# A change to a kernel

A Trainium2 kernel in raw Bass. Each change is traced through the code before it is run; then its result is given, and at the end why.

## The inputs

From the reference program:

~~~python
D_MODEL = 2048
BATCH = 1
SEQ = 512
DEPTH = 1
GRID_W = 64
CTX_LEN = 256
MIX_WIDTH = D_MODEL
N_DIR = 2
LRU_WIDTH = MIX_WIDTH // 2
LRU_HEADS = 16
LRU_HEAD_DIM = LRU_WIDTH // LRU_HEADS
CONV_WIDTH = 4
LRU_C = 8.0
RWKV_WIDTH = MIX_WIDTH - LRU_WIDTH
RWKV_HEAD_DIM = 64
RWKV_HEADS = RWKV_WIDTH // RWKV_HEAD_DIM
DECAY_LORA = 64
AAA_LORA = 64
GATE_LORA = 160
RWKV_COLS = 3 * RWKV_WIDTH + N_DIR * DECAY_LORA + N_DIR * AAA_LORA + GATE_LORA
IN_COLS = 2 * LRU_WIDTH + RWKV_COLS
PEER_HEADS = 8
PEER_N_KEYS = 128
PEER_N_EXPERTS = PEER_N_KEYS * PEER_N_KEYS
PEER_D_QUERY = 256
PEER_TOPK = 16
PEER_BLOCK = 128
ALPHA = (2.0 * DEPTH) ** 0.25
BETA = (8.0 * DEPTH) ** -0.25
LN_EPS = 1e-5
GN_EPS = 64e-5
kernel_name = 'hybrid_rglru_rwkv7_peer_dit_trunk'
~~~

The reference program's inputs, by name, type and shape:

~~~text
x: float32 [1, 512, 2048]
c: float32 [1, 2048]
ctx: float32 [1, 256, 2048]
c_ctx: float32 [2048]
ada_w: float32 [1, 2048, 12288]
ada_b: float32 [1, 12288]
w_in: float32 [1, 2048, 5536]
lru_conv_w: float32 [1, 4, 1024]
lru_conv_b: float32 [1, 1024]
lru_wa: float32 [1, 2, 16, 64, 64]
lru_ba: float32 [1, 2, 1024]
lru_wx: float32 [1, 2, 16, 64, 64]
lru_bx: float32 [1, 2, 1024]
lru_lambda: float32 [1, 2, 1024]
rwkv_mu: float32 [1, 2, 3488]
rwkv_w0: float32 [1, 2, 1024]
rwkv_w2: float32 [1, 2, 64, 1024]
rwkv_a0: float32 [1, 2, 1024]
rwkv_a2: float32 [1, 2, 64, 1024]
rwkv_g2: float32 [1, 160, 1024]
rwkv_k_k: float32 [1, 1024]
rwkv_k_a: float32 [1, 1024]
rwkv_r_k: float32 [1, 16, 64]
rwkv_gn_g: float32 [1, 1024]
rwkv_gn_b: float32 [1, 1024]
w_out: float32 [1, 2048, 2048]
ln1_g: float32 [1, 2048]
ln1_b: float32 [1, 2048]
peer_wq: float32 [1, 2048, 2048]
peer_subkeys: float32 [1, 8, 2, 128, 128]
peer_u: float32 [1, 16384, 2048]
peer_v: float32 [1, 16384, 2048]
ln2_g: float32 [1, 2048]
ln2_b: float32 [1, 2048]
~~~

## The kernel

This version passes the check below. Parts that the changes do not touch are left out, as marked.

~~~python
from contextlib import ExitStack
import numpy as np
import concourse.bass as bass
from concourse import mybir
FP32 = mybir.dt.float32
FP32R = mybir.dt.float32r
BF16 = mybir.dt.bfloat16
U32 = mybir.dt.uint32
ALU = mybir.AluOpType
ACT = mybir.ActivationFunctionType
AX = mybir.AxisListType.X
P = 128
D = 2048
KT = D // P
LAT, CTX = 512, 256
LAT0 = CTX + 1
TW = LAT0 + LAT
LRU = 1024
LT = LRU // P
# ... lines 20 to 25 left out
HD = 64
HEADS = 16
C = 128
PEER_HEADS, NK, TOPK = 8, 128, 16
HP = 2 * PEER_HEADS
GROUP = 8
DU = 256
# ... lines 33 to 38 left out
AW = 4
class Env:
# ... lines 41 to 48 left out
def modulation(nc, e, a):
    with ExitStack() as ctx:
# ... lines 51 to 54 left out
        acc = [ctx.enter_context(nc.psum_tensor(f"ada_acc{b}", [P, AW, 2], FP32)) for b in range(2)]
        cond_loaded, bias_loaded, act_ready, used, evicted, const_loaded = sems(
            nc, ctx, "cond_loaded", "adab_loaded", "cond_act_ready", "ada_w_used", "ada_evicted", "const_loaded")
        loaded = sems(nc, ctx, "ada_w0_loaded", "ada_w1_loaded")
        n_loads = MOD_TILES // AW
        with nc.Block() as block:
            @block.sync
            def _(sp):
                sp.dma_start(cond[:], a["cond"]).then_inc(cond_loaded, 16)
                for b in range(2):
                    sp.dma_start(w[b][:], a["ada_w"][b]).then_inc(loaded[b], 16)
                with sp.Fori(0, n_loads // 2 - 1) as i:
                    for b in range(2):
                        sp.wait_ge(used, 2 * i + b + 1)
                        sp.dma_start(w[b][:], a["ada_w"][bass.ds(2 * i + b + 2, 1)].rearrange("o p j n -> p (o j) n")
                                     ).then_inc(loaded[b], 16)
# ... lines 71 to 79 left out
            def _(pe):
                pe.wait_ge(act_ready, 1)
                with pe.Fori(0, n_loads // 2) as i:
                    for b in range(2):
                        pe.wait_ge(loaded[b], 16 * i + 16)
                        pe.wait_ge(evicted, 2 * i + b + 1)
                        for j in range(AW):
                            for k in range(KT):
                                last = nc.tensor.matmul(acc[b][:, j, :], w[b][:, j, k * P:(k + 1) * P], cond_act[:, k, :],
                                                        start=(k == 0), stop=(k == KT - 1))
                        last.then_inc(used, 1)
            @block.vector
            def _(dve):
                dve.sem_inc(evicted, 2)
                dve.wait_ge(bias_loaded, 16)
                with dve.Fori(0, n_loads // 2) as i:
                    for b in range(2):
                        dve.wait_ge(used, 2 * i + b + 1)
                        t = bass.ds((2 * i + b) * AW, AW)
                        nc.vector.tensor_tensor(e.mod[:, t, :], acc[b][:], e.bias[:, t, :], ALU.add).then_inc(evicted, 1)
def projection(nc, name, weights, first, count, rhs_hi, rhs_lo, spans, evict_vector, evict_bufs, store, prologue=None):
    with ExitStack() as ctx:
        sb = lambda n, s, d=FP32: ctx.enter_context(nc.sbuf_tensor(name + n, s, d))
        raw = [sb(f"raw{b}", [P, KT * P]) for b in range(2)]
        hi = [sb(f"hi{b}", [P, KT * P], FP32R) for b in range(2)]
        lo = [sb(f"lo{b}", [P, KT * P], FP32R) for b in range(2)]
        acc = [[ctx.enter_context(nc.psum_tensor(f"{name}acc{b}{s}", [P, w], FP32)) for s, (_, w, _) in enumerate(spans)]
               for b in range(2)]
        hi_done, lo_done, products, landed, evicted = sems(
            nc, ctx, name + "hi_done", name + "lo_done", name + "products", name + "landed", name + "evicted")
        loaded = sems(nc, ctx, name + "loaded0", name + "loaded1")
        stored, output_free = sems(nc, ctx, name + "stored", name + "output_free")
        assert count % 2 == 0
        with nc.Block() as block:
            @block.sync
# ... lines 115 to 151 stand in the diff
                with pe.Fori(0, count // 2) as i:
                    for b in range(2):
                        pe.wait_ge(lo_done, 2 * i + b + 1)
                        pe.wait_ge(landed, 2 * i + b + 1)
                        for k in range(KT):
                            ks = slice(k * P, (k + 1) * P)
                            for n, (wt, x) in enumerate(((hi, rhs_hi), (hi, rhs_lo), (lo, rhs_hi))):
                                for s, (c0, w, _) in enumerate(spans):
                                    last = nc.tensor.matmul(acc[b][s][:], wt[b][:, ks], x[:, k, c0:c0 + w],
                                                            start=(k == 0 and n == 0), stop=(k == KT - 1 and n == 2))
                        last.then_inc(products, 1)
            @block.gpsimd
            def _(pool):
                if store is not None:
                    pool.sem_inc(output_free, 2)
                    with pool.Fori(0, count // 2) as i:
                        for b in range(2):
                            pool.wait_ge(evicted, 2 * i + b + 3)
                            store(pool, 2 * i + b, b).then_inc(stored, 16)
                            pool.wait_ge(stored, 32 * i + 16 * b + 16)
                            pool.sem_inc(output_free, 1)
def modulated_input(nc, e, a, x_hi, x_lo):
    with ExitStack() as ctx:
# ... lines 175 to 180 left out
        tables_loaded, one_plus, posed, modded, hi_done, lo_done = sems(
            nc, ctx, "pos_loaded", "scale_ready", "posed", "modded", "x_hi_done", "x_lo_done")
        loaded = sems(nc, ctx, "x0_loaded", "x1_loaded")
        sc1 = e.one_plus_scale
        with nc.Block() as block:
            @block.sync
            def _(sp):
                sp.dma_start(rows[:], a["pos_rows"]).then_inc(tables_loaded, 16)
                sp.dma_start(cols[:], a["pos_cols"]).then_inc(tables_loaded, 16)
                for k in range(KT):
# ... lines 191 to 193 left out
                    sp.dma_start(xc[b][:], a["ctx"][k]).then_inc(loaded[b], 16)
                    sp.dma_start(xl[b][:], a["x"][k]).then_inc(loaded[b], 16)
            @block.vector
            def _(dve):
# ... lines 198 to 201 left out
                for k in range(KT):
                    b = k % 2
                    dve.wait_ge(loaded[b], 32 * (k // 2 + 1))
# ... lines 205 to 209 left out
                    if k >= 2:
                        dve.wait_ge(lo_done, k - 1)
# ... lines 212 to 214 left out
                    dve.wait_ge(hi_done, k + 1)
                    nc.vector.tensor_tensor(x_lo[:, k, 0:CTX], hc[b][:], x_hi[:, k, 0:CTX].bitcast(FP32), ALU.subtract)
                    nc.vector.tensor_tensor(x_lo[:, k, CTX:], hl[b][:], x_hi[:, k, CTX:].bitcast(FP32), ALU.subtract
                                            ).then_inc(lo_done, 1)
            @block.scalar
            def _(act):
                for k in range(KT):
                    b = k % 2
                    act.wait_ge(modded, k + 1)
                    nc.scalar.activation(x_hi[:, k, 0:CTX], hc[b][:], ACT.Copy)
                    nc.scalar.activation(x_hi[:, k, CTX:], hl[b][:], ACT.Copy).then_inc(hi_done, 1)
def in_projection(nc, e, a):
    with ExitStack() as ctx:
# ... lines 228 to 233 left out
        diff, half = sb("p_diff", [P, TW]), sb("p_half", [P, TW])
# ... lines 235 to 248 left out
        for tag, first, count, lat_only in (("pb_", 0, BOTH_TILES, False), ("pl_", BOTH_TILES, LAT_TILES, True)):
# ... lines 250 to 253 left out
            def shift(dve, unit, b, first=first, step=step, cols=cols, prev=prev, cur=cur, nxt=nxt):
                at = bass.ds(unit + first, 1)
                m = landing[b]
                n = unit * 3
                nc.vector.tensor_tensor(diff[:, cols], m[:, prev], m[:, cur], ALU.subtract).then_inc(step, 1)
# ... lines 259 to 262 left out
                nc.vector.tensor_tensor(diff[:, cols], m[:, nxt], m[:, cur], ALU.subtract).then_inc(step, 1)
# ... lines 264 to 266 left out
            def store(eng, unit, b, first=first, cols=cols):
                dst = e.p_dram[bass.ds(unit + first, 1)].rearrange("o p n -> p (o n)")
                return eng.dma_start(dst[:, cols], mixed[b][:, cols])
            spans = [(CTX, LAT, LAT0 + 1)] if lat_only else [(CTX, LAT, LAT0 + 1), (0, CTX, 1)]
            projection(nc, tag, a["w_in"], first, count, x_hi, x_lo, spans, shift, landing, store)
# ... lines 272 to 274 left out
X_SEGS = ((0, CTX), (XL, LAT))
class Chain:
    def __init__(self, engine, sem, base=0):
        self.engine, self.sem, self.base, self.n = engine, sem, base, 0
# ... lines 279 to 284 left out
def rglru(nc, e, a):
    with ExitStack() as ctx:
# ... lines 287 to 295 left out
        acc = [[[ctx.enter_context(nc.psum_tensor(f"lru_acc{b}{g}{s}", [P, n], FP32)) for s, (_, n) in enumerate(X_SEGS)]
# ... lines 297 to 302 left out
        with nc.Block() as block:
# ... lines 304 to 385 left out
            def _(act):
# ... lines 387 to 390 left out
                for d in range(2):
                    if d:
                        act.wait_ge(scanned, d)
                    for j in range(LT):
                        n = d * LT + j
                        act.wait_ge(gates, n + 1)
                        for g, (dst, bias) in enumerate(((gate_a, 5 + d), (gate_x, 7 + d))):
                            for s, (c0, w_) in enumerate(X_SEGS):
                                ins = nc.scalar.activation(dst[:, j, c0:c0 + w_], acc[n % 2][g][s][:], ACT.Sigmoid,
# ... lines 400 to 415 left out
            def _(pe):
                pe.wait_ge(w_loaded, 64)
                for d in range(2):
                    for j in range(LT):
# ... lines 420 to 423 left out
                        for g in range(2):
                            for s, (c0, w_) in enumerate(X_SEGS):
                                last = nc.tensor.matmul(acc[n % 2][g][s][:], w[g][:, d * LT + j, :], xc[:, j, c0:c0 + w_],
                                                        start=True, stop=True)
                        last.then_inc(gates, 1)
LEVELS = 7
PAIRS = HEADS // 2
BANKS = 8
BANK = 512
def slot(p, s):
    return (p // 2) * 4 + s * 2 + p % 2
def chunk_fills(lat):
    fills = [(("zw", h), "act") for h in range(2)] + [(("za", h), "act") for h in range(2)]
    fills += [(("norm", h), "dve") for h in range(2)]
    if lat:
        fills += [(("bonus", h), "dve") for h in range(2)]
    fills += [((t, h), "act") for t in ("bT", "kT", "vT") for h in range(2)]
    fills += [((m, q, s), "dve") for q in range(4) for m in ("Mb", "Mk") for s in range(2)]
    for level in range(1, LEVELS + 1):
        fills += [(("X", level, q), "dve") for q in range(4)]
        for q in range(4):
            if 1 < level < LEVELS:
                fills.append((("T", level, q), "act"))
            fills.append((("Tt", level, q), "act"))
    fills += [(("rhs", h), "act") for h in range(2)] + [(("U", h), "act") for h in range(2)]
# ... lines 449 to 468 stand in the diff
        sb = lambda n, s, d=FP32: ctx.enter_context(nc.sbuf_tensor("rw_" + n, s, d))
        y_acc, bonus = sb("y_acc", [P, PAIRS, LAT]), sb("bonus_acc", [P, PAIRS, LAT])
        ident, ones = sb("ident", [P, P]), sb("head_ones", [P, P])
        vec = sb("vec", [P, 9, PAIRS])
        with ExitStack() as inner:
            rwkv_scan(nc, e, a, ctx, inner, y_acc, bonus, ident, ones, vec)
        rwkv_out(nc, e, a, y_acc, bonus, ones, vec)
def rwkv_scan(nc, e, a, ctx, inner, y_acc, bonus, ident, ones, vec):
# ... lines 477 to 483 left out
    level_mask = sb("level_mask", [P, 2, LEVELS, C])
# ... lines 485 to 488 left out
    sq, rk = w_ex, w_r
# ... lines 490 to 493 left out
    Mb, Mk = sb("Mb", [P, HEADS, 2, C]), sb("Mk", [P, HEADS, 2, C])
    X, T, Tt = (sb(n, [P, HEADS, C]) for n in ("X", "T", "Tt"))
    rhs, U = sb("rhs", [P, LRU]), sb("U", [P, LRU])
    S, S_mid, S_sum = (sb(n, [P, PAIRS, HD]) for n in ("S", "S_mid", "S_sum"))
    banks = [inner.enter_context(nc.psum_tensor(f"rw_bank{b}", [P, BANK], FP32)) for b in range(BANKS)]
    (const_loaded, raw_loaded, tanh_done, sq_ready, norm_ready, rsqrt_ready, rk_ready, cum_ready, weights_ready, tilde_ready,
     state_ready, filled_act, filled_dve, act_read, dve_read, v_step, raw_free, a_step, bonus_done) = sems(
# ... lines 501 to 507 stand in the diff
        def __iter__(self):
            n, act, dve, v, loads, n_lat = 0, 0, 0, 0, 0, 0
            for d in range(2):
# ... lines 511 to 518 stand in the diff
    def token(d, lat, count, i):
        return i * -C + (count - 1) * C if d else i * C
    with nc.Block() as block:
        @block.sync
        def _(sp):
            consts = [(ident, a["ident"]), (ones, a["rwkv_ones"]), (vec, a["rwkv_vec"]), (w2, a["rwkv_w2"]), (a2, a["rwkv_a2"]),
# ... lines 525 to 527 left out
            for d, lat, count, base in Loops():
                with sp.Fori(0, count) as i:
                    first = sp.snap(token(d, lat, count, i) + (LAT0 if lat else 0))
                    sp.wait_ge(raw_free, base["n"] + i + 1)
                    at = bass.ds(first, C)
                    for dst, tile in ((k, K0), (v, V0)) + (((r, R0),) if lat else ()):
                        sp.dma_start(dst[:], e.p_dram[tile:tile + LT].rearrange("t p n -> p t n")[:, :, at]).then_inc(raw_loaded, 16)
                    sp.dma_start(lora[:], e.p_dram[LORA0:LORA0 + 2].rearrange("t p n -> p t n")[:, :, at]).then_inc(raw_loaded, 16)
        @block.scalar
# ... lines 537 to 549 stand in the diff
                        for h in range(2):
                            src = read((kind, h))
                            for q in range(4):
                                p = 4 * h + q
                                ins = nc.scalar.activation(dst[:, p, :], src[:, q * C:(q + 1) * C], ACT.Sigmoid,
                                                           bias=vec[:, row + d, p:p + 1])
                            ins.then_inc(act_read, 1)
# ... lines 557 to 565 left out
                    for kind, dst in (("bT", BT), ("kT", KTT), ("vT", VT)):
                        for h in range(2):
                            nc.scalar.activation(dst[:, h * BANK:(h + 1) * BANK], read((kind, h))[:], ACT.Copy).then_inc(act_read, 1)
                    for level in range(1, LEVELS + 1):
                        for q in range(4):
                            if 1 < level < LEVELS:
                                nc.scalar.activation(T[:, 4 * q:4 * q + 4, :].rearrange("p h n -> p (h n)"), read(("T", level, q))[:],
                                                     ACT.Copy).then_inc(act_read, 1)
                            nc.scalar.activation(Tt[:, 4 * q:4 * q + 4, :].rearrange("p h n -> p (h n)"), read(("Tt", level, q))[:],
                                                 ACT.Copy).then_inc(act_read, 1)
                    for s in range(2):
                        nc.scalar.activation(rhs[:].rearrange("p (q s n) -> p q s n", s=2, n=HD)[:, :, s, :],
                                             read(("rhs", s))[:].rearrange("p (q n) -> p q n", n=HD), ACT.Copy).then_inc(act_read, 1)
                    for h in range(2):
                        nc.scalar.activation(U[:, h * BANK:(h + 1) * BANK], read(("U", h))[:], ACT.Copy).then_inc(act_read, 1)
        @block.vector
        def _(dve):
            dve.sem_inc(dve_read, 1)
            dve.sem_inc(raw_free, 1)
            dve.wait_ge(const_loaded, 16 * 7)
            nc.vector.tensor_copy(ident_b[:], ident[:])
            nc.vector.memset(restart[:], 1.0).then_inc(v_step, 1)
            dve.wait_ge(v_step, 1)
            nc.vector.memset(restart[:, :, 0:1], 0.0)
# ... lines 590 to 596 stand in the diff
                with dve.Fori(0, count) as i:
                    n = base["n"] + i
# ... lines 599 to 608 stand in the diff
                    act_has_read(("zw", 1))
                    flat = lambda t: t[:].rearrange("p h n -> p (h n)")
                    flip = slice(None, None, -1) if d else slice(None)
                    c.ordered(nc.vector.tensor_tensor_scan(flat(cum)[:, flip], flat(restart), flat(sg)[:, flip], 0.0, ALU.mult, ALU.add))
                    m = C // 2 if d else C // 2 - 1
                    c.ordered(nc.vector.tensor_copy(mid[:], cum[:, :, m]))
                    c.ordered(nc.vector.tensor_tensor(cum[:], cum[:], bcast(mid, C), ALU.subtract))
                    act_has_read(("za", 1))
                    c.ordered(nc.vector.scalar_tensor_tensor(out=kd[:], in0=rate[:], scalar=1.0, in1=bcast(vec[:, 5, :], C),
                                                             op0=ALU.subtract, op1=ALU.mult))
                    c.ordered(nc.vector.scalar_tensor_tensor(out=kd[:], in0=kd[:], scalar=1.0, in1=k[:], op0=ALU.add, op1=ALU.mult))
                    if lat:
                        c.ordered(nc.vector.tensor_tensor(rk[:], r[:], kd[:], ALU.mult))
                        nc.vector.tensor_tensor(rk[:], rk[:], bcast(vec[:, 6, :], C), ALU.mult).then_inc(rk_ready, 1)
                    for h in range(2):
# ... lines 624 to 637 stand in the diff
                    c.ordered(nc.vector.tensor_tensor(kraw[:], kraw[:], nrm[:], ALU.mult))
                    c.ordered(nc.vector.tensor_tensor(rate[:], rate[:], kraw[:], ALU.mult))
                    dve.wait_ge(weights_ready, n + 1)
                    nc.vector.scalar_tensor_tensor(out=AR[:, :, 0, :], in0=kraw[:], scalar=-1.0, in1=w_ex[:], op0=ALU.mult, op1=ALU.mult)
                    nc.vector.tensor_tensor(Bt[:], rate[:], w_inv[:], ALU.mult)
                    if lat:
# ... lines 644 to 646 left out
                    nc.vector.tensor_tensor(S_mid[:], S[:], bcast(w_mid, HD), ALU.mult).then_inc(state_ready, 1)
                    act_has_read(("vT", 1))
                    dve.sem_inc(raw_free, 1)
                    for q in range(4):
                        for m_, dst in (("Mb", Mb), ("Mk", Mk)):
                            for s in range(2):
                                src = read((m_, q, s))
                                at = slice(4 * q + 2 * s, 4 * q + 2 * s + 2)
                                if lat:
                                    mask = tri[:, d, None, :, :].to_broadcast([P, 2, 2, C])
                                    nc.vector.tensor_tensor(dst[:, at, :, :], src[:].rearrange("p (h m n) -> p h m n", h=2, m=2),
                                                            mask, ALU.mult).then_inc(dve_read, 1)
                                else:
                                    mask = tri[:, d, 0, None, :].to_broadcast([P, 2, C])
                                    nc.vector.tensor_tensor(dst[:, at, 0, :], src[:, 0:2 * C].rearrange("p (h n) -> p h n", h=2),
                                                            mask, ALU.mult).then_inc(dve_read, 1)
                    for level in range(1, LEVELS + 1):
                        for q in range(4):
                            mask = level_mask[:, d, level - 1, None, :].to_broadcast([P, 4, C])
                            nc.vector.tensor_tensor((X if level > 1 else T)[:, 4 * q:4 * q + 4, :],
                                                    read(("X", level, q))[:].rearrange("p (h n) -> p h n", h=4), mask, ALU.mult
                                                    ).then_inc(dve_read, 1)
                    if lat:
                        for h in range(2):
                            half = slice(4 * h, 4 * h + 4)
                            src = read(("Y", h))[:].rearrange("p (h n) -> p h n", n=C)
                            if d:
                                ins = nc.vector.tensor_tensor(y_acc[:, half, tok], y_acc[:, half, tok], src, ALU.add)
                            else:
                                ins = nc.vector.tensor_copy(y_acc[:, half, tok], src)
# ... lines 677 to 683 stand in the diff
        @block.tensor
# ... lines 685 to 707 stand in the diff
                        for h in range(2):
                            out = fill((kind, h))
# ... lines 710 to 733 stand in the diff
                                half = slice(s * HD, (s + 1) * HD)
                                for pp in range(2):
# ... lines 736 to 802 stand in the diff
        gd, g2 = sb("gd", [P, 2, LAT]), sb("g2", [P, 2, LRU])
        yc, sq, rstd = ([sb(f"{n}{b}", [P, LAT]) for b in range(2)] for n in ("yc", "sq", "rstd"))
        eps = sb("eps", [P, 1])
        psum = lambda n: [ctx.enter_context(nc.psum_tensor(f"ro_{n}{b}", [P, LAT], FP32)) for b in range(2)]
        mean, var, gate = psum("mean"), psum("var"), psum("gate")
        loaded, gd_ready, eps_ready, summed, centred, squared, var_done, rstd_done, gate_done, finished, stored, a_step, v_step = sems(
# ... lines 809 to 811 left out
        with nc.Block() as block:
            @block.sync
            def _(sp):
                sp.dma_start(gd[:], e.p_dram[GD0:GD0 + 2].rearrange("t p n -> p t n")[:, :, LAT0:]).then_inc(loaded, 16)
                sp.dma_start(g2[:], a["rwkv_g2"]).then_inc(loaded, 16)
# ... lines 817 to 820 left out
            def _(pe):
                for p in range(PAIRS):
# ... lines 823 to 825 left out
                    nc.tensor.matmul(mean[b][:], ones[:], y_acc[:, p, :], start=True, stop=True).then_inc(summed, 1)
# ... lines 827 to 832 left out
                    nc.tensor.matmul(var[b][:], ones[:], sq[b][:], start=True, stop=True).then_inc(var_done, 1)
            @block.scalar
            def _(act):
                act.wait_ge(loaded, 32)
# ... lines 837 to 845 left out
            def _(dve):
                nc.vector.memset(eps[:], GN_EPS).then_inc(eps_ready, 1)
                c = Chain(dve, v_step)
                for p in range(PAIRS):
# ... lines 850 to 853 left out
                    nc.vector.tensor_tensor(sq[b][:], yc[b][:], yc[b][:], ALU.mult).then_inc(squared, 1)
# ... lines 855 to 857 left out
                    c.ordered(nc.vector.tensor_tensor(yc[b][:], yc[b][:], bonus[:, p, :], ALU.add))
                    dve.wait_ge(gate_done, p + 1)
                    nc.vector.tensor_tensor(y, yc[b][:], gate[b][:], ALU.mult).then_inc(finished, 1)
def residual_input(nc, e, a, z, hi, lo):
    with ExitStack() as ctx:
# ... lines 863 to 865 left out
        x_loaded, hi_done, lo_done, posed, scaled = sems(nc, ctx, "ri_x_loaded", "ri_hi_done", "ri_lo_done", "ri_posed", "ri_scaled")
        loaded = sems(nc, ctx, "ri_merged0_loaded", "ri_merged1_loaded")
        with nc.Block() as block:
            @block.sync
            def _(sp):
# ... lines 871 to 873 left out
                for q in range(4):
                    if q >= 2:
                        sp.wait_ge(hi_done, q - 1)
                        sp.wait_ge(lo_done, q - 1)
                    sp.dma_start(merged[q % 2][:], e.merged_dram[4 * q:4 * q + 4].rearrange("t p n -> p t n")).then_inc(loaded[q % 2], 16)
            @block.scalar
            def _(act):
                for q in range(4):
                    act.wait_ge(loaded[q % 2], 16 * (q // 2 + 1))
                    nc.scalar.activation(hi[:, 4 * q:4 * q + 4, :], merged[q % 2][:], ACT.Copy).then_inc(hi_done, 1)
            @block.vector
            def _(dve):
                for q in range(4):
                    dve.wait_ge(hi_done, q + 1)
                    at = slice(4 * q, 4 * q + 4)
                    nc.vector.tensor_tensor(lo[:, at, :], merged[q % 2][:], hi[:, at, :].bitcast(FP32), ALU.subtract).then_inc(lo_done, 1)
# ... lines 890 to 899 left out
def layer_norm(nc, a, name, z, gain, bias, finish):
    with ExitStack() as ctx:
# ... lines 902 to 904 left out
        sq = [sb(f"sq{b}", [P, LAT]) for b in range(2)]
# ... lines 906 to 911 left out
        with nc.Block() as block:
# ... lines 913 to 918 left out
            def _(pe):
# ... lines 920 to 923 left out
                for k in range(KT):
                    pe.wait_ge(squared, k + 1)
                    nc.tensor.matmul(var[:], mean_of[:], sq[k % 2][:], start=(k == 0), stop=(k == KT - 1)).then_inc(sq_used, 1)
# ... lines 927 to 960 left out
def out_projection(nc, e, a):
    with ExitStack() as ctx:
        sb = lambda n, s, d=FP32: ctx.enter_context(nc.sbuf_tensor(n, s, d))
        z = sb("z1", [P, KT, LAT])
        with ExitStack() as inner:
            hi, lo = e.h_hi, e.h_lo
# ... lines 967 to 974 left out
        def finish(ctx, sb, normed):
            h2 = [sb(f"h2{b}", [P, LAT]) for b in range(2)]
            modded, hi_done, lo_done, stored = sems(nc, ctx, "h2_modded", "h2_hi_done", "h2_lo_done", "x1_stored")
# ... lines 978 to 993 left out
def queries(nc, e, a):
    with ExitStack() as ctx:
# ... lines 996 to 999 left out
        def store(eng, unit, b):
# ... lines 1001 to 1004 left out
SPREAD = 16
BANKFUL = 4
def route(nc, e, a):
    with ExitStack() as ctx:
# ... lines 1009 to 1017 left out
        total, landed = sb("total", [P, PEER_HEADS]), sb("landed", [P, 1])
# ... lines 1019 to 1022 left out
        s_acc = [ctx.enter_context(nc.psum_tensor(f"rt_s{b}", [P, 4 * NK], FP32)) for b in range(2)]
        t_acc = ctx.enter_context(nc.psum_tensor("rt_t", [P, 3 * P], FP32))
# ... lines 1025 to 1029 left out
        tiles, turns, fills = LAT // P, P // SPREAD, P // BANKFUL
        per_turn = SPREAD // BANKFUL
        with nc.Block() as block:
# ... lines 1033 to 1046 left out
            def _(pe):
# ... lines 1048 to 1051 left out
                with pe.Fori(0, tiles) as t:
                    pe.wait_ge(q_loaded, 16 * t + 16)
                    for g in range(4):
                        pe.wait_ge(score_read, 4 * t + g + 1)
                        for j in range(4):
                            last = nc.tensor.matmul(s_acc[g % 2][:, j * NK:(j + 1) * NK], q[:, 4 * g + j, :], keys[:, 4 * g + j, :],
# ... lines 1058 to 1061 left out
                    for j in range(3):
                        last = nc.tensor.transpose(t_acc[:, j * P:(j + 1) * P], chosen[:, j, :], ident[:])
# ... lines 1064 to 1168 left out
def experts(nc, e, a, f):
    chunks, v_units = NK, D // DU
    groups, units = chunks // GROUP, GROUP + v_units
    with ExitStack() as ctx:
        sb = lambda n, s, d=FP32: ctx.enter_context(nc.sbuf_tensor("ex_" + n, s, d))
        raw = [sb(f"raw{b}", [P, KT * P]) for b in range(2)]
        hi, lo = ([sb(f"{n}{b}", [P, KT * P], FP32R) for b in range(2)] for n in ("hi", "lo"))
# ... lines 1176 to 1179 left out
        hi_done, lo_done, products, gelu_done, weighted, w_ready, added, w_step, gates_free = sems(
            nc, ctx, "ex_hi_done", "ex_lo_done", "ex_products", "gelu_ready", "act_weighted", "w_ready", "v_added", "w_step", "gates_free")
        loaded = sems(nc, ctx, "ex_raw0_loaded", "ex_raw1_loaded")
        g_loaded = sems(nc, ctx, "gates0_loaded", "gates1_loaded")
        assert units % 2 == 0 and GROUP % 2 == 0
        with nc.Block() as block:
# ... lines 1186 to 1215 left out
            def _(dve):
                dve.sem_inc(lo_done, 2)
                dve.sem_inc(weighted, 2)
                def low(g, u):
                    dve.wait_ge(hi_done, g * units + u + 3)
                    nc.vector.tensor_tensor(lo[u % 2][:], raw[u % 2][:], hi[u % 2][:].bitcast(FP32), ALU.subtract).then_inc(lo_done, 1)
# ... lines 1222 to 1252 left out
            def _(pe):
# ... lines 1254 to 1258 left out
                with pe.Fori(0, groups) as g:
                    for u in range(units):
# ... lines 1261 to 1267 left out
                        else:
                            v = u - GROUP
                            for h in range(2):
                                pe.wait_ge(added, (g * v_units + v) * 2 + h + 1)
                                for c in range(GROUP):
                                    if v == 0 and h == 0:
                                        pe.wait_ge(w_ready, g * GROUP + c + 1)
                                    ds = slice(c * DU + h * P, c * DU + (h + 1) * P)
# ... lines 1276 to 1278 left out
def final(nc, e, a, f, out):
    with ExitStack() as ctx:
        x1 = [ctx.enter_context(nc.sbuf_tensor(f"x1_{b}", [P, LAT], FP32)) for b in range(2)]
        scaled, added, step = sems(nc, ctx, "x1_scaled", "x1_added", "gate2_step")
        loaded = sems(nc, ctx, "x1_0_loaded", "x1_1_loaded")
# ... lines 1284 to 1346 left out
def tail(nc, e, a, out):
    with ExitStack() as ctx:
        with ExitStack() as inner:
            e.h_hi, e.h_lo = (inner.enter_context(nc.sbuf_tensor(n, [P, KT, LAT], FP32R)) for n in ("h_hi", "h_lo"))
# ... lines 1351 to 1370 left out
def shape_constants():
    i = np.arange(P)
    row, col = i[:, None], i[None, :]
# ... lines 1374 to 1387 left out
def lay_out(inputs):
# ... lines 1389 to 1400 left out
    order = [w[:, 0:LRU], w[:, k:v], w[:, v:lora], w[:, lora:gd], w[:, LRU:o], w[:, r:k],
# ... lines 1402 to 1441 left out
~~~

## The check

Each version is built for the chip and then run in the instruction-level simulator with its race detector on. The run must end, and the outputs must be finite and agree with the reference within bounds. A version can fail by a data race, a semaphore race, a deadlock, NaN or inf, wrong values, a read of memory that it has not written, or a refusal by the build. The simulator fills memory that was never written with NaN and refuses most reads of bytes that still belong to an earlier tile.

## Change 1, to the kernel above

~~~diff
--- before.py
+++ after.py
@@ -115,37 +115,55 @@
             def _(sp):
                 for b in range(2):
                     sp.dma_start(raw[b][:], weights[first + b]).then_inc(loaded[b], 16)
-                if count > 2:
-                    with sp.Fori(0, count // 2 - 1) as i:
-                        for b in range(2):
-                            sp.wait_ge(hi_done, 2 * i + b + 1)
-                            sp.wait_ge(lo_done, 2 * i + b + 1)
-                            sp.dma_start(raw[b][:], weights[bass.ds(2 * i + (b + 2 + first), 1)].rearrange("o p n -> p (o n)")
-                                         ).then_inc(loaded[b], 16)
+                with sp.Fori(0, count // 2 - 1) as i:
+                    for b in range(2):
+                        sp.wait_ge(hi_done, 2 * i + b + 1)
+                        sp.wait_ge(lo_done, 2 * i + b + 1)
+                        sp.dma_start(raw[b][:], weights[bass.ds(2 * i + (b + 2 + first), 1)].rearrange("o p n -> p (o n)")
+                                     ).then_inc(loaded[b], 16)
             @block.scalar
             def _(act):
                 act.sem_inc(landed, 2)
-                with act.Fori(0, count // 2) as i:
-                    for b in range(2):
-                        act.wait_ge(loaded[b], 16 * i + 16)
-                        act.wait_ge(products, 2 * i + b + 1)
-                        nc.scalar.activation(hi[b][:], raw[b][:], ACT.Copy).then_inc(hi_done, 1)
-                        act.wait_ge(products, 2 * i + b + 3)
-                        act.wait_ge(evicted, 2 * i + b + 1)
-                        for s, (_, w, col) in enumerate(spans):
-                            last = nc.scalar.activation(evict_bufs[b][:, col:col + w], acc[b][s][:], ACT.Copy)
-                        last.then_inc(landed, 1)
+                def high(i, b):
+                    act.wait_ge(loaded[b], 16 * i + 16)
+                    act.wait_ge(products, 2 * i + b + 1)
+                    nc.scalar.activation(hi[b][:], raw[b][:], ACT.Copy).then_inc(hi_done, 1)
+                def land(i, b):
+                    act.wait_ge(products, 2 * i + b + 3)
+                    act.wait_ge(evicted, 2 * i + b + 1)
+                    for s, (_, w, col) in enumerate(spans):
+                        last = nc.scalar.activation(evict_bufs[b][:, col:col + w], acc[b][s][:], ACT.Copy)
+                    last.then_inc(landed, 1)
+                high(0, 0)
+                with act.Fori(0, count // 2 - 1) as i:
+                    high(i, 1)
+                    land(i, 0)
+                    high(i + 1, 0)
+                    land(i, 1)
+                high(count // 2 - 1, 1)
+                land(count // 2 - 1, 0)
+                land(count // 2 - 1, 1)
             @block.vector
             def _(dve):
                 dve.sem_inc(evicted, 2)
-                with dve.Fori(0, count // 2) as i:
-                    for b in range(2):
-                        dve.wait_ge(hi_done, 2 * i + b + 1)
-                        nc.vector.tensor_tensor(lo[b][:], raw[b][:], hi[b][:].bitcast(FP32), ALU.subtract).then_inc(lo_done, 1)
-                        dve.wait_ge(landed, 2 * i + b + 3)
-                        if store is not None:
-                            dve.wait_ge(output_free, 2 * i + b + 1)
-                        evict_vector(dve, 2 * i + b, b).then_inc(evicted, 1)
+                def low(i, b):
+                    dve.wait_ge(hi_done, 2 * i + b + 1)
+                    nc.vector.tensor_tensor(lo[b][:], raw[b][:], hi[b][:].bitcast(FP32), ALU.subtract).then_inc(lo_done, 1)
+                def evict(i, b):
+                    dve.wait_ge(landed, 2 * i + b + 3)
+                    if store is not None:
+                        dve.wait_ge(output_free, 2 * i + b + 1)
+                    dve.wait_ge(evicted, 2 * i + b + 2)
+                    evict_vector(dve, 2 * i + b, b).then_inc(evicted, 1)
+                low(0, 0)
+                with dve.Fori(0, count // 2 - 1) as i:
+                    low(i, 1)
+                    evict(i, 0)
+                    low(i + 1, 0)
+                    evict(i, 1)
+                low(count // 2 - 1, 1)
+                evict(count // 2 - 1, 0)
+                evict(count // 2 - 1, 1)
             @block.tensor
             def _(pe):
                 pe.sem_inc(products, 2)
@@ -449,20 +467,13 @@
     if lat:
         fills += [(("Y", h), "dve") for h in range(2)]
     return fills + [(("S",), "dve")]
-class Ring:
-    def __init__(self, lat):
-        self.fills = chunk_fills(lat)
-        self.order = {name: n for n, (name, _) in enumerate(self.fills)}
-        self.reads = {"act": 0, "dve": 0}
-        self.count = {}
-        for name, reader in self.fills:
-            self.reads[reader] += 1
-            self.count[name] = (reader, self.reads[reader])
-    def bank(self, name):
-        return self.order[name] % BANKS
-    def before(self, name):
-        n = self.order[name] - BANKS
-        return self.fills[n][0] if n >= 0 else None
+def fill_tables(lat):
+    bank, count, total = {}, {}, {"act": 0, "dve": 0}
+    for n, (name, engine) in enumerate(chunk_fills(lat)):
+        bank[name] = n % BANKS
+        total[engine] += 1
+        count[name] = total[engine]
+    return bank, count, total
 V_STEPS = {False: 10, True: 12}
 def rwkv(nc, e, a):
     with ExitStack() as ctx:
@@ -501,7 +512,7 @@
         nc, ctx, "rw_const_loaded", "rw_raw_loaded", "rw_tanh_done", "sq_ready", "norm_ready", "rsqrt_ready", "rk_ready", "cum_ready",
         "weights_ready", "tilde_ready", "state_ready", "filled_for_act", "filled_for_dve", "act_read", "dve_read", "rw_v_step",
         "raw_free", "rw_a_step", "bonus_done")
-    rings = {lat: Ring(lat) for lat in (False, True)}
+    tables = {lat: fill_tables(lat) for lat in (False, True)}
     def bcast(t, n):
         return t[:, :, None].to_broadcast([P, PAIRS, n])
     class Loops:
@@ -511,8 +522,8 @@
                 for lat, count in ((False, CTX // C), (True, LAT // C)):
                     yield d, lat, count, dict(n=n, act=act, dve=dve, v=v, loads=loads, lat=n_lat)
                     n += count
-                    act += count * rings[lat].reads["act"]
-                    dve += count * rings[lat].reads["dve"]
+                    act += count * tables[lat][2]["act"]
+                    dve += count * tables[lat][2]["dve"]
                     v += count * V_STEPS[lat]
                     loads += count * (64 if lat else 48)
                     n_lat += count * lat
@@ -537,13 +548,13 @@
         def _(act):
             act.sem_inc(act_read, 1)
             for d, lat, count, base in Loops():
-                ring = rings[lat]
+                bank_of, count_at, per_chunk = tables[lat]
                 loads = 64 if lat else 48
                 with act.Fori(0, count) as i:
                     n = base["n"] + i
                     def read(name):
-                        act.wait_ge(filled_act, base["act"] + i * ring.reads["act"] + ring.count[name][1])
-                        return banks[ring.bank(name)]
+                        act.wait_ge(filled_act, base["act"] + i * per_chunk["act"] + count_at[name])
+                        return banks[bank_of[name]]
                     act.wait_ge(raw_loaded, base["loads"] + i * loads + loads)
                     nc.scalar.activation(tw[:], lora[:, 0, :], ACT.Tanh).then_inc(tanh_done, 1)
                     for kind, dst, row in (("zw", sg, 0), ("za", rate, 2)):
@@ -590,7 +601,7 @@
             nc.vector.memset(bonus[:], 0.0).then_inc(v_step, 1)
             dve.wait_ge(v_step, 2)
             for d, lat, count, base in Loops():
-                ring = rings[lat]
+                bank_of, count_at, per_chunk = tables[lat]
                 loads = 64 if lat else 48
                 if not lat:
                     nc.vector.memset(S[:], 0.0)
@@ -599,10 +610,10 @@
                     tok = bass.ds(dve.snap(token(d, lat, count, i)), C)
                     c = Chain(dve, v_step, base["v"] + 2 + i * V_STEPS[lat])
                     def read(name):
-                        dve.wait_ge(filled_dve, base["dve"] + i * ring.reads["dve"] + ring.count[name][1])
-                        return banks[ring.bank(name)]
+                        dve.wait_ge(filled_dve, base["dve"] + i * per_chunk["dve"] + count_at[name])
+                        return banks[bank_of[name]]
                     def act_has_read(name):
-                        dve.wait_ge(act_read, base["act"] + i * ring.reads["act"] + ring.count[name][1] + 1)
+                        dve.wait_ge(act_read, base["act"] + i * per_chunk["act"] + count_at[name] + 1)
                     dve.wait_ge(raw_loaded, base["loads"] + i * loads + loads)
                     c.ordered(nc.vector.tensor_tensor(kraw[:], k[:], bcast(vec[:, 4, :], C), ALU.mult))
                     nc.vector.tensor_tensor(sq[:], kraw[:], kraw[:], ALU.mult).then_inc(sq_ready, 1)
@@ -624,14 +635,14 @@
                         ins = nc.vector.tensor_scalar(nrm[:, 4 * h:4 * h + 4, :].rearrange("p h n -> p (h n)"), read(("norm", h))[:],
                                                       1e-24, None, ALU.max)
                         ins.then_inc(dve_read, 1)
-                    dve.wait_ge(dve_read, base["dve"] + i * ring.reads["dve"] + ring.count[("norm", 1)][1] + 1)
+                    dve.wait_ge(dve_read, base["dve"] + i * per_chunk["dve"] + count_at[("norm", 1)] + 1)
                     dve.sem_inc(norm_ready, 1)
                     if lat:
                         for h in range(2):
                             half = slice(4 * h, 4 * h + 4)
                             nc.vector.tensor_tensor(Kt[:, half, :], read(("bonus", h))[:].rearrange("p (h n) -> p h n", n=C), v[:, half, :],
                                                     ALU.mult).then_inc(dve_read, 1)
-                        dve.wait_ge(dve_read, base["dve"] + i * ring.reads["dve"] + ring.count[("bonus", 1)][1] + 1)
+                        dve.wait_ge(dve_read, base["dve"] + i * per_chunk["dve"] + count_at[("bonus", 1)] + 1)
                         c.ordered(nc.vector.tensor_tensor(bonus[:, :, tok], bonus[:, :, tok], Kt[:], ALU.add))
                     nc.vector.tensor_tensor(w_ex[:], cum[:], sg[:], ALU.subtract).then_inc(cum_ready, 1)
                     dve.wait_ge(rsqrt_ready, n + 1)
@@ -677,7 +688,7 @@
                             ins.then_inc(dve_read, 1)
                     nc.vector.tensor_tensor(S_sum[:], read(("S",))[:].rearrange("p (h n) -> p h n", n=HD), S_mid[:], ALU.add
                                             ).then_inc(dve_read, 1)
-                    dve.wait_ge(dve_read, base["dve"] + (i + 1) * ring.reads["dve"] + 1)
+                    dve.wait_ge(dve_read, base["dve"] + (i + 1) * per_chunk["dve"] + 1)
                     end = 0 if d else C - 1
                     c.ordered(nc.vector.tensor_tensor(S[:], S_sum[:], w_r[:, :, end, None].to_broadcast([P, PAIRS, HD]), ALU.mult))
                     assert c.n == V_STEPS[lat], c.n
@@ -685,23 +696,17 @@
         def _(pe):
             pe.wait_ge(v_step, 2)
             for d, lat, count, base in Loops():
-                ring = rings[lat]
+                bank_of, count_at, per_chunk = tables[lat]
                 with pe.Fori(0, count) as i:
                     n = base["n"] + i
-                    def fill(name, *operands):
-                        before = ring.before(name)
-                        last = {"act": 0, "dve": 0}
-                        for other in operands + ((before,) if before is not None else ()):
-                            reader, m = ring.count[other]
-                            last[reader] = max(last[reader], m)
-                        for reader, sem in (("act", act_read), ("dve", dve_read)):
-                            if last[reader]:
-                                pe.wait_ge(sem, base[reader] + i * ring.reads[reader] + last[reader] + 1)
-                        return banks[ring.bank(name)]
-                    def full_(ins, name):
-                        ins.then_inc(filled_act if ring.count[name][0] == "act" else filled_dve, 1)
-                    pe.wait_ge(act_read, base["act"] + i * ring.reads["act"] + 1)
-                    pe.wait_ge(dve_read, base["dve"] + i * ring.reads["dve"] + 1)
+                    def fill(name):
+                        return banks[bank_of[name]]
+                    def wait_act(name):
+                        pe.wait_ge(act_read, base["act"] + i * per_chunk["act"] + count_at[name] + 1)
+                    def wait_dve(name):
+                        pe.wait_ge(dve_read, base["dve"] + i * per_chunk["dve"] + count_at[name] + 1)
+                    pe.wait_ge(act_read, base["act"] + i * per_chunk["act"] + 1)
+                    pe.wait_ge(dve_read, base["dve"] + i * per_chunk["dve"] + 1)
                     rows = slice(d * HD, (d + 1) * HD)
                     pe.wait_ge(tanh_done, n + 1)
                     for kind, wt, src in (("zw", w2, tw[rows, :]), ("za", a2, lora[rows, 1, :])):
@@ -710,24 +715,30 @@
                             for q in range(4):
                                 p = 4 * h + q
                                 ins = nc.tensor.matmul(out[:, q * C:(q + 1) * C], wt[rows, p * P:(p + 1) * P], src, start=True, stop=True)
-                            full_(ins, (kind, h))
+                            ins.then_inc(filled_act, 1)
                     pe.wait_ge(sq_ready, n + 1)
                     for h in range(2):
-                        full_(nc.tensor.matmul(fill(("norm", h))[:], ones[:], sq[:, 4 * h:4 * h + 4, :], start=True, stop=True), ("norm", h))
+                        nc.tensor.matmul(fill(("norm", h))[:], ones[:], sq[:, 4 * h:4 * h + 4, :], start=True, stop=True).then_inc(filled_dve, 1)
                     if lat:
                         pe.wait_ge(rk_ready, base["lat"] + i + 1)
                         for h in range(2):
-                            full_(nc.tensor.matmul(fill(("bonus", h))[:], ones[:], rk[:, 4 * h:4 * h + 4, :], start=True, stop=True),
-                                  ("bonus", h))
+                            nc.tensor.matmul(fill(("bonus", h))[:], ones[:], rk[:, 4 * h:4 * h + 4, :], start=True, stop=True
+                                             ).then_inc(filled_dve, 1)
                     pe.wait_ge(tilde_ready, n + 1)
                     for kind, src in (("bT", Bt), ("kT", Kt), ("vT", v)):
                         for h in range(2):
                             out = fill((kind, h))
                             for q in range(4):
                                 ins = nc.tensor.transpose(out[:, q * C:(q + 1) * C], src[:, 4 * h + q, :], ident[:])
-                            full_(ins, (kind, h))
+                            ins.then_inc(filled_act, 1)
                     width = 2 if lat else 1
                     for q in range(4):
+                        if q == 0:
+                            wait_act(("bT", 1))
+                        elif q == 1:
+                            wait_act(("vT", 1))
+                        else:
+                            wait_dve(("Mk", q - 2, 1))
                         for m, src in (("Mb", Bt), ("Mk", Kt)):
                             for s in range(2):
                                 out = fill((m, q, s))
@@ -736,67 +747,77 @@
                                     p = 2 * q + pp
                                     ins = nc.tensor.matmul(out[:, pp * width * C:(pp + 1) * width * C], src[half, p, :],
                                                            AR[half, p, 0:width, :], start=True, stop=True)
-                                full_(ins, (m, q, s))
+                                ins.then_inc(filled_dve, 1)
                     for level in range(1, LEVELS + 1):
                         for q in range(4):
-                            needs = ("Mb", q, 1) if level == 1 else ("X", 1, q) if level == 2 else ("T", level - 1, q)
-                            out = fill(("X", level, q), needs)
+                            if level == 1:
+                                wait_dve(("Mk", 2 if q < 3 else 3, 1))
+                            elif level > 2:
+                                wait_act(("T", level - 1, q))
+                            out = fill(("X", level, q))
                             nc.tensor.matmul(out[:], ident_b[:], ident_b[:, None, :].to_broadcast([P, 4, P]), start=True, stop=False)
                             for j in range(4):
                                 sl = 4 * q + j
                                 ins = nc.tensor.matmul(out[:, j * C:(j + 1) * C], Mb[:, sl, 0, :],
                                                        ident[:] if level == 1 else T[:, sl, :], start=False, stop=j == 3)
-                            full_(ins, ("X", level, q))
+                            ins.then_inc(filled_dve, 1)
                         x = X if level > 1 else T
                         for q in range(4):
-                            needs = (("X", level, q),) + ((("Tt", level - 1, q),) if level > 1 else ())
+                            if level > 1 and q == 0:
+                                wait_act(("Tt", level - 1, 3))
+                            wait_dve(("X", level, q))
                             if 1 < level < LEVELS:
-                                out = fill(("T", level, q), *needs)
+                                out = fill(("T", level, q))
                                 for j in range(4):
                                     sl = 4 * q + j
                                     ins = nc.tensor.matmul(out[:, j * C:(j + 1) * C], Tt[:, sl, :], x[:, sl, :], start=True, stop=True)
-                                full_(ins, ("T", level, q))
-                            out = fill(("Tt", level, q), *needs)
+                                ins.then_inc(filled_act, 1)
+                            out = fill(("Tt", level, q))
                             for j in range(4):
                                 sl = 4 * q + j
                                 ins = nc.tensor.matmul(out[:, j * C:(j + 1) * C], x[:, sl, :], ident[:] if level == 1 else Tt[:, sl, :],
                                                        start=True, stop=True)
-                            full_(ins, ("Tt", level, q))
+                            ins.then_inc(filled_act, 1)
                     pe.wait_ge(state_ready, n + 1)
                     heads = [(h, q, s) for h in range(2) for q in range(4) for s in range(2)]
                     for s, p in [(s, p) for s in range(2) for p in range(PAIRS)]:
                         half, at = slice(s * HD, (s + 1) * HD), slice(p * HD, (p + 1) * HD)
                         if p == 0:
-                            out = fill(("rhs", s), ("vT", 1), ("Mk", 3, 1))
+                            out = fill(("rhs", s))
                         nc.tensor.matmul(out[:, at], Mk[:, slot(p, s), 0, :], VT[:, p * P + s * HD:p * P + (s + 1) * HD], start=True, stop=False)
                         ins = nc.tensor.matmul(out[:, at], AR[half, p, 0, :], S_mid[half, p, :], start=False, stop=True)
                         if p == PAIRS - 1:
-                            full_(ins, ("rhs", s))
+                            ins.then_inc(filled_act, 1)
                     for h, q, s in heads:
                         p, at = 4 * h + q, slice(q * P + s * HD, q * P + (s + 1) * HD)
                         if (q, s) == (0, 0):
-                            out = fill(("U", h), ("rhs", 1), ("Tt", LEVELS, 3))
+                            if h == 0:
+                                wait_act(("rhs", 1))
+                            out = fill(("U", h))
                         ins = nc.tensor.matmul(out[:, at], Tt[:, slot(p, s), :], rhs[:, p * P + s * HD:p * P + (s + 1) * HD], start=True, stop=True)
                         if (q, s) == (3, 1):
-                            full_(ins, ("U", h))
+                            ins.then_inc(filled_act, 1)
                     if lat:
                         for h, q, s in heads:
                             p, half, at = 4 * h + q, slice(s * HD, (s + 1) * HD), slice(q * C, (q + 1) * C)
                             col = slice(p * P + s * HD, p * P + (s + 1) * HD)
                             if (q, s) == (0, 0):
-                                out = fill(("Y", h), ("U", h))
+                                wait_act(("U", h))
+                                out = fill(("Y", h))
                             nc.tensor.matmul(out[half, at], VT[:, col], Mk[:, slot(p, s), 1, :], start=True, stop=False)
                             nc.tensor.matmul(out[half, at], U[:, col], Mb[:, slot(p, s), 1, :], start=False, stop=False)
                             ins = nc.tensor.matmul(out[half, at], S_mid[half, p, :], AR[half, p, 1, :], start=False, stop=True)
                             if (q, s) == (3, 1):
-                                full_(ins, ("Y", h))
-                    out = fill(("S",), ("U", 1))
+                                ins.then_inc(filled_dve, 1)
+                    if not lat:
+                        wait_act(("U", 1))
+                    out = fill(("S",))
                     for h, q, s in heads:
                         p, half = 4 * h + q, slice(s * HD, (s + 1) * HD)
                         col = slice(p * P + s * HD, p * P + (s + 1) * HD)
                         nc.tensor.matmul(out[half, p * HD:(p + 1) * HD], BT[:, col], U[:, col], start=True, stop=False)
                         ins = nc.tensor.matmul(out[half, p * HD:(p + 1) * HD], KTT[:, col], VT[:, col], start=False, stop=True)
-                    full_(ins, ("S",))
+                    ins.then_inc(filled_dve, 1)
 def rwkv_out(nc, e, a, y_acc, bonus, ones, vec):
     with ExitStack() as ctx:
         sb = lambda n, s, d=FP32: ctx.enter_context(nc.sbuf_tensor("ro_" + n, s, d))
~~~

### Trace

1. Hunks in order.
 - Projection, sync: the guard `if count > 2` goes.
 - Projection, scalar: the loop splits into `high` and `land`, skewed one unit; touches `hi`, `evict_bufs`, `acc`, `hi_done`, `landed`.
 - Projection, vector: splits into `low` and `evict`, with a new `dve.wait_ge(evicted, 2 * i + b + 2)`; touches `lo`, `lo_done`, `evicted`.
 - `Ring` becomes `fill_tables`; `rings` becomes `tables`; `Loops` uses `tables[lat][2]`; act and dve use `per_chunk`, `count_at`, `bank_of`.
 - PE in the scan: `fill` no longer waits; hand-placed `wait_act`/`wait_dve` replace it, and `full_` becomes direct `then_inc`. Eight PSUM banks, `act_read`, `dve_read`, `filled_act`, `filled_dve`.

2. The guard. Does `Fori(0, count // 2 - 1)` ever get zero trips? `in_projection` passes `BOTH_TILES` and `LAT_TILES`, whose definitions are left out. The widths suggest many tiles each (LRU 2x8, RWKV 3x8, plus lora and gate tiles), and 2048-wide outputs give 16. No printed line shows a count of 2.

3. Scalar order with u = 2i+b: high 0, then per trip high 2i+1, land 2i, high 2i+2, land 2i+1; the tail is high, land, land. With count 16 the loop has 7 trips: high reaches 14, land reaches 13; the tail does high 15, land 14, land 15. Every unit occurs once, in order.
 `products` starts at 2. `high(u)` waits u+1, so units through u-2 are multiplied and `hi[b]` is free. `land(u)` waits u+3, so unit u is multiplied, and `evicted >= u+1`, so eviction u-2 is done and `evict_bufs[b]` is free. `high(i + 1, 0)` waits `loaded[0] >= 16i+32`, the second load on trip 0. These are the old thresholds.

4. Vector order: low 0, low 1, evict 0, low 2, evict 1, and so on. `low(u)` waits `hi_done >= u+1`; `high(u)` had waited for product u-2, so `lo[b]` is free. `evict(u)` waits `landed >= u+3`, as before. The new wait asks `evicted >= u+2`: after `sem_inc(evicted, 2)` evict 0 passes at 2, evict 1 needs 3 from evict 0, evict 15 needs 17 after fifteen evictions. It asks only for earlier increments of the same queue, so it cannot block itself, and it orders the shared `diff` and `half` from unit to unit.

5. Can the skew deadlock? PE unit u waits `lo_done >= u+1` and `landed >= u+1`.
 - Start: high 0, low 0, product 0; high 1 (products 2 met), low 1, product 1.
 - land 0 at products 3, evict 0.
 - high 2 needs products 3 and the reload, which needs `hi_done >= 1` and `lo_done >= 1`: met. low 2 sits behind evict 0, which needs only land 0, `output_free >= 1` (preset 2) and evicted 2.
 - PE 2 needs `lo_done` 3 and `landed` 3: both follow. land 1 needs products 4.
 - Pool's store of u needs `evicted >= u+3`; evict u+2 then needs `output_free >= u+3`, which follows store u.
 Each wait points at earlier work; the tail needs nothing from a later unit. No cycle.
 In the tail `unit` is a Python integer, so `bass.ds(unit + first, 1)` gets an integer; the hidden lines of the evictors are not guessed at.

6. `fill_tables`. For each name `bank = n % BANKS`, and `count` is the running total of its reader, exactly the old `reads` and `count`. `tables[lat][2]` is the totals dictionary, unpacked as `per_chunk`. The `then_inc` targets: zw, za, bT, kT, vT, T, Tt, rhs, U go to `filled_act`; norm, bonus, Mb, Mk, X, Y, S to `filled_dve`. These match `chunk_fills`.

7. Bank reuse: fill n overwrites fill n-8. Numbering without lat: zw 0-1, za 2-3, norm 4-5, bT 6-7, kT 8-9, vT 10-11, M 12-27 (four per q: Mb0, Mb1, Mk0, Mk1), X1 28-31, Tt1 32-35, X2 36-39, T2/Tt2 40-47, X3 48-51, T3/Tt3 52-59, with 12 per level up to 95, X7 96-99, Tt7 100-103, rhs 104-105, U 106-107, S 108. With lat, bonus takes 6-7, everything after moves by 2, Y is 110-111 and S 112.
 Fills 0-7 are covered by the waits at chunk head for all reads of the earlier chunks.

8. The transposes have no wait on reads except `tilde_ready`. Are the overwritten banks read?
 - Without lat: kT over zw, vT over za.
 - With lat: bT over zw, kT over za, vT over norm.
 The vector queue waits `act_has_read(("za", 1))`, and waits `dve_read` for norm 1 and, with lat, bonus 1, all before it writes `AR` and `Bt`. The increment of `tilde_ready` itself is in unprinted lines, but PE needs it for `Bt` and `Kt`, made after those waits. So the order is carried transitively.

9. M blocks. q=0 overwrites norm 0-1 and bT 0-1 without lat, bonus 0-1 and bT 0-1 with lat: dve part by step 8, act part by `wait_act(("bT", 1))`. q=1 overwrites kT 0-1 and vT 0-1: `wait_act(("vT", 1))`. q=2 and 3 overwrite q-2's four: `wait_dve(("Mk", q - 2, 1))`, the last of them. Covered.

10. Levels.
 - X1 (28-31) over q=2's fills: `wait_dve(Mk,2,1)`. Its data `Mb` slots 4q to 4q+3 need (Mb,q,1): q 0-2 precede Mk,2,1, and q=3 waits Mk,3,1.
 - Tt1 (32-35) over q=3's fills: that last wait covers it; data by `wait_dve(X,1,q)`.
 - X2 (36-39) over X1: all four waited already, and these are its data in `T`.
 - T2/Tt2 (40-47): 40-43 over Tt1, by `wait_act(Tt,1,3)`; 44 is T(q=2) over X2 q=0, 45 over q=1, 46 is T(q=3) over q=2, 47 is Tt(q=3) over q=3, each X wait already passed.
 - X3 (48-51) over T2 q0, Tt2 q0, T2 q1, Tt2 q1, while waiting T2 q0, q1, q2, q3. Tt2 q0 precedes T2 q1 in the act count, and Tt2 q1 precedes T2 q3. Covered.
 - T3/Tt3 (52-59): 52-55 over T2 and Tt2 of q 2-3, by `wait_act(Tt,2,3)`; 56-59 over X3.
 Levels 4 to 6 repeat with a shift of 12. X7 over 88-91 waits T6 q; Tt7 over 92-95 waits Tt6 q3. Covered.

11. Ends. rhs over X7 q0-1, U over X7 q2-3: each already waited at Tt7. rhs data: `VT` by the vT wait, `Mk` by Mk,3,1, `S_mid` by `state_ready`. U data: `wait_act(("rhs", 1))` counts past Tt7 q3 too. Y over Tt7 q0-1: the same wait; data by `wait_act(("U", h))`. S over Tt7 q2 with lat and Tt7 q0 without: covered; `U` half 1 by Y's h=1 wait or `if not lat: wait_act(("U", 1))`. `BT` and `KTT` have lower act counts.

12. Could dropped waits have protected buffers written by readers? Act and DVE write `T`, `Tt`, `X`, `Mb` only after a `filled` count from a later PE instruction, and the Trainium skill states matmuls complete in program order. PE's instruction order is unchanged, so those orders hold.

13. Weighing. No race, bank conflict, cycle or miscounted threshold is found. The riskiest new access is the wait-free reuse of the zw, za, norm and bonus banks after `tilde_ready`; `act_has_read(("za", 1))` and the `dve_read` waits ahead of `AR` close it. Residual risk lies in unprinted lines: the counts, the evictors with integer units, any leftover use of `ring`. The forecast is a pass.

Verdict before the run: it passes the check (chance of passing: 88 in 100).

### Result

The version passed the check.

## Why change 1 passed

A near version failed with a data race:

~~~text
RaceCondition: Single-core race (core 0)
WRITE(p_diff) without proper synchronization with prior op READ(p_diff) which is DVE instruction #118, but this WRITE is only synchronized with DVE instructions through #117.
Prior Instruction I-775 : DVE TensorScalarPtr out=[dt.float32@p_mixed0_set:[[769, 128], [1, 769]]] in=[dt.float32@p_diff_set:[[769, 128], [1, 769]], dt.float32@mu_set:R[DVE_tmp_780][[88, 128], [2, 1]], dt.float32@p_half_set:[[769, 128], [1, 769]]] op0=AluOpType.mult reverse0=False op1=AluOpType.add reverse1=False apply_transpose=False is_tensor_scalar_addr=False is_scalar_tensor_tensor=True is_tensor_tensor_scan=False negate_second_output=False  update:S[pb_evicted]++1
[cut]
~~~

From that version to this one:

~~~diff
--- before.py
+++ after.py
@@ -154,4 +154,5 @@
                     if store is not None:
                         dve.wait_ge(output_free, 2 * i + b + 1)
+                    dve.wait_ge(evicted, 2 * i + b + 2)
                     evict_vector(dve, 2 * i + b, b).then_inc(evicted, 1)
                 low(0, 0)
~~~

The fragile place is the skewed vector order in `projection`. In `in_projection` the evictor is `shift`, which uses one `diff` and one `half` for every unit; its first instruction writes `diff[:, cols]`.

In the earlier loop, `low` of unit u was issued after the eviction of u-1. Its `lo_done` increment fed the product of u, then `landed`, then the eviction of u, so that wait also covered the eviction of u-1.

After the skew the queue runs `low(i, 1)`, `evict(i, 0)`, `low(i + 1, 0)`, `evict(i, 1)`. The `low` behind `landed` for unit u now comes before the eviction of u-1, and `output_free` reaches only the store of u-2.

The near version shows the hole. A `diff` write is ordered through DVE #117, while #118, the instruction that reads `p_diff`, writes `p_mixed0` and increments `pb_evicted`, is still uncovered. The message names that reader but prints no writer instruction; likely it is the first subtract of the next `shift`. The one added line, `dve.wait_ge(evicted, 2 * i + b + 2)`, waits on exactly that increment: 2 preset plus u evictions.

The message reports a write after a read on one engine; the Trainium skill's VectorE page states the related rule for a read after a write, that the drain between two Vector instructions does not make it safe without a semaphore. The check asks for a wait in the write-after-read case too.

On a chip. No chip run of this version is shown, and a pass in the simulator leaves that open.

The trace in hindsight. The forecast was right. Step 4 decided it: it noted that the new wait "orders the shared `diff` and `half` from unit to unit", and its counts recompute (3 for unit 1, 17 for unit 15). It did not name the `lo_done` to `landed` chain that the skew broke, and step 13 ranked the PSUM bank reuse as riskiest instead. 

Step 2 leaned on counts left out, step 5 on integer units in left-out lines, step 8 on an unprinted `tilde_ready` increment. The pass settles for the simulator that integer units build, that the unguarded trip count works and that no left-out line still needs `Ring`.

To carry over. When a loop is software-pipelined on one engine, list which earlier instruction each cross-engine wait used to cover through issue order, and check that scratch shared between successive units still has a wait on the previous unit's last reader.
